# A change to a kernel

A Trainium2 kernel in Tile for eight cores. Each change is traced through the code before it is run; then its result is given, and at the end why.

## The inputs

From the reference program:

~~~python
D_MODEL = 1024
BATCH = 1
SEQ = 1024
DEPTH = 1
POOL_WINDOWS = (2, 4, 8, 16)
POOL_GROUPS = len(POOL_WINDOWS)
POOL_GROUP_DIM = D_MODEL // 8
POOL_WIDTH = POOL_GROUPS * POOL_GROUP_DIM
SGU_CHUNK = 128
SGU_HEADS = 8
SGU_WIDTH = D_MODEL
SGU_HEAD_DIM = SGU_WIDTH // SGU_HEADS
N_BRANCHES = 2
IN_WIDTH = POOL_WIDTH + 2 * SGU_WIDTH + N_BRANCHES * D_MODEL
SPLITS = (POOL_WIDTH,
          POOL_WIDTH + SGU_WIDTH,
          POOL_WIDTH + 2 * SGU_WIDTH,
          POOL_WIDTH + 2 * SGU_WIDTH + D_MODEL)
N_EXPERTS = 16
CAPACITY_FACTOR = 2
D_EXPERT = 2 * D_MODEL
ALPHA = (2 * DEPTH) ** 0.25
BETA = (8 * DEPTH) ** -0.25
LN_EPS = 1e-5
kernel_name = "hybrid_pool_sgu_ec_moe_deepnorm"
_drawn_inputs = setup_float32
def setup_float32(seed: int = 0) -> dict:
    key = jax.random.key(0)
    ks = jax.random.split(key, 24)
    def nrm(k, shape, scale):
        return jax.random.normal(k, shape, jnp.float32) * scale
    L, D = DEPTH, D_MODEL
    return {
        "x": nrm(ks[0], (BATCH, SEQ, D), 1.0),
        "in_ln_g": 1.0 + nrm(ks[1], (D,), 0.01),
        "in_ln_b": nrm(ks[2], (D,), 0.01),
        "w_in": nrm(ks[3], (L, D, IN_WIDTH), D ** -0.5),
        "b_in": nrm(ks[4], (L, IN_WIDTH), 0.01),
        "pool_w": nrm(ks[5], (L, POOL_GROUPS, POOL_GROUP_DIM, POOL_GROUP_DIM), POOL_GROUP_DIM ** -0.5),
        "pool_scale": 1.0 + nrm(ks[6], (L, POOL_WIDTH), 0.1),
        "sgu_ln_g": 1.0 + nrm(ks[7], (L, SGU_WIDTH), 0.01),
        "sgu_ln_b": nrm(ks[8], (L, SGU_WIDTH), 0.01),
        "sgu_w": nrm(ks[9], (L, SGU_HEADS, SGU_CHUNK, SGU_CHUNK), 0.5 * SGU_CHUNK ** -0.5),
        "sgu_b": 1.0 + nrm(ks[10], (L, SGU_HEADS, SGU_CHUNK), 0.1),
        "p_a": nrm(ks[11], (L, POOL_WIDTH, D), BETA * POOL_WIDTH ** -0.5),
        "p_b": nrm(ks[12], (L, SGU_WIDTH, D), BETA * SGU_WIDTH ** -0.5),
        "w_out": nrm(ks[13], (L, D, D), BETA * D ** -0.5),
        "ln1_g": 1.0 + nrm(ks[14], (L, D), 0.01),
        "ln1_b": nrm(ks[15], (L, D), 0.01),
        "w_router": nrm(ks[16], (L, D, N_EXPERTS), D ** -0.5),
        "w_gate": nrm(ks[17], (L, N_EXPERTS, D, D_EXPERT), D ** -0.5),
        "w_up": nrm(ks[18], (L, N_EXPERTS, D, D_EXPERT), D ** -0.5),
        "w_down": nrm(ks[19], (L, N_EXPERTS, D_EXPERT, D), BETA * D_EXPERT ** -0.5),
        "ln2_g": 1.0 + nrm(ks[20], (L, D), 0.01),
        "ln2_b": nrm(ks[21], (L, D), 0.01),
    }
def setup_float32(seed=0):
    import zlib
    import numpy as np
    out = dict(_drawn_inputs(seed))
    spreads = {}
    factors = {'in_ln_g': 4.703,
     'in_ln_b': 5.425,
     'b_in': 8.0,
     'pool_scale': 3.679,
     'sgu_ln_g': 8.0,
     'sgu_ln_b': 8.0,
     'sgu_b': 4.91,
     'ln1_g': 5.102,
     'ln1_b': 5.657,
     'ln2_g': 5.907,
     'ln2_b': 5.493}
    for name, (base, spread) in spreads.items():
        noise = np.random.default_rng([zlib.crc32(name.encode()), seed]).standard_normal(out[name].shape)
        drawn = base * np.exp(spread * noise) if base else spread * noise
        out[name] = __import__('jax').numpy.asarray(drawn.astype(out[name].dtype))
    for name, factor in factors.items():
        out[name] = (out[name] * factor).astype(out[name].dtype)
    return out
def setup_inputs():
    return {k: jnp.asarray(v).astype(jnp.bfloat16) for k, v in setup_float32(0).items()}
~~~

## The kernel

This version passes the check below. Parts that the changes do not touch are left out, as marked.

~~~python
from contextlib import ExitStack
import numpy as np
import ml_dtypes
import concourse.bass as bass
from concourse import mybir
from concourse.kernels.custom_comms.operand import DstId, remote_transfer
from concourse.libnrt import PhysicalAddress, get_dma_mask_from_physical, logical_to_physical_core_id
F32, BF16, F16 = mybir.dt.float32, mybir.dt.bfloat16, mybir.dt.float16
ALU = mybir.AluOpType
ACT = mybir.ActivationFunctionType
AX = mybir.AxisListType
ALPHA = 2.0 ** 0.25
EPS = 1e-5
GROUPS = [list(range(8))]
NRING = 10
NS = 52
ON_ACT, ON_DVE = (0, 1, 3, 5), (2, 4, 6)
def input_shard_spec():
    ax = ("core_a", "core_b", "hbm")
    return {
        "w_gate": (None, ax, None, None),
        "w_up": (None, ax, None, None),
        "w_down": (None, ax, None, None),
        "p_a": (None, None, "hbm"),
        "p_b": (None, None, "hbm"),
        "sgu_w": (None, "hbm", None, None),
        "sgu_b": (None, "hbm", None),
        "sgu_ln_g": (None, "hbm"),
        "sgu_ln_b": (None, "hbm"),
        "pool_w": (None, "hbm", None, None),
        "pool_scale": (None, "hbm"),
    }
def _tables():
# ... lines 34 to 51 left out
    for R in range(8):
        sel[:, 0, 518 + R] = sum(128 if q in ON_DVE else 64 for q in range(R)) + (448 - 64 * R if R in ON_ACT else 0)
    for c in range(8):
        for e in range(2):
# ... lines 56 to 70 left out
    bf = ml_dtypes.bfloat16
    return square, half, pool, sel.reshape(256, 526).astype(bf), cs.reshape(148, NS).astype(bf)
def kernel(tc, ins, outs):
    nc = tc.nc
    V, S, G, T = nc.vector, nc.scalar, nc.gpsimd, nc.tensor
# ... lines 76 to 84 left out
    with ExitStack() as ctx:
        cp = ctx.enter_context(tc.tile_pool(name="const", bufs=1))
        ring = ctx.enter_context(tc.tile_pool(name="ring", bufs=NRING))
        apool = ctx.enter_context(tc.tile_pool(name="act", bufs=1))
        class AP:
            def tile(self, shape, dt, name, tag=None):
                return apool.tile(shape, dt, name=name, tag=tag or name, bufs={"f4": 3, "c2": 8}.get(tag, 1))
        ap = AP()
        tp = ctx.enter_context(tc.tile_pool(name="tmp", bufs=2))
        pp = ctx.enter_context(tc.tile_pool(name="ps", bufs=8, space=bass.MemoryType.PSUM))
        def bank(shape=(128, 512), dt=F32):
            return pp.tile(list(shape), dt, name="bank", tag="bank")
        wz = cp.tile([128, 128], BF16, name="wz")
        V.memset(wz[:], 0.0)
        def warm(n):
            ps = bank((128, 4, 128))
            for i in range(n):
                T.matmul(ps[:], wz[:], wz[:].rearrange("p (o c) -> p o c", o=1).broadcast_to([128, 4, 128]), start=(i == 0), stop=(i == n - 1))
        warm(12)
        ld = nc.sync.dma_start
        xm = ap.tile([128, 2, 1024], BF16, name="xm", tag="f4")
        xh = ap.tile([32, 1024], BF16, name="xh", tag="c2")
# ... lines 107 to 109 left out
        hf = cp.tile([128, 128], F16, name="hf")
# ... lines 111 to 115 left out
        poolt = ap.tile([128, 1056], F16, name="poolt", tag="pa1")
        prow = ap.tile([1, 1056], F16, name="prow", tag="yb")
        ld(prow[:], pool_d[bass.ds(pid, 1), :])
        cst = cp.tile([74, NS], BF16, name="cst")
        ld(cst[:], cs_d[bass.ds(par * 74, 74), :])
        mhalf = cp.tile([128, 1], F32, name="mhalf")
        G.memset(mhalf[:], -0.5)
        ones16 = cp.tile([128, 128], F16, name="ones16")
        G.memset(ones16[:], 1.0)
        rows = cp.tile([74, 128], BF16, name="rows")
        r0 = 0
        for src in (ins["b_in"][0, :], ins["in_ln_g"][:], ins["in_ln_b"][:], ins["sgu_ln_g"][0, :],
                    ins["pool_scale"][0, :], ins["ln1_g"][0, :], ins["ln1_b"][0, :]):
# ... lines 129 to 131 left out
        sq = cp.tile([128, 256], BF16, name="sq")
        ld(sq[:], square_d[:, :])
        S.preload_act_table(ACT.Gelu_apprx_tanh)
        def kview(src):
            return src.rearrange("(k p) c -> p k c", p=128)
        def slot(dt=BF16):
            return ring.tile([128, 4096], dt, name="wchunk", tag="w")
        def v3(t, o, k, c):
            return t[:, o:o + k * c].rearrange("p (k c) -> p k c", k=k)
        def ldw(dst, src, step=1):
            for k in range(0, src.shape[1], step):
                ld(dst[:, k:k + step, :], src[:, k:k + step, :])
# ... lines 144 to 148 left out
        vbias = cp.tile([1, 512], BF16, name="vbias")
        ld(vbias[:], ins["b_in"][0:1, bass.ds(par * 512 + 1536, 512)])
        ldw(wv[:, 4:8], wvs[:, 4:8], 2)
        sgw = cp.tile([128, 4, 128], BF16, name="sgw")
# ... lines 153 to 156 left out
        sgb = cp.tile([1, 512], BF16, name="sgb")
        ld(sgb[:], ins["sgu_b"][0:1].rearrange("o h p -> o (h p)"))
        bcv = cp.tile([128, 512], BF16, name="bcv")
# ... lines 160 to 166 left out
        pw = cp.tile([128, 2, 128], BF16, name="pw")
        ld(pw[:], ins["pool_w"][0].rearrange("g c d -> c g d"))
        wr = cp.tile([128, 8, 16], BF16, name="wr")
# ... lines 170 to 183 left out
        selt = cp.tile([32, 526], BF16, name="selt")
        ld(selt[:], sel_d[bass.ds(pid * 32, 32), :])
        def cols(t, i):
            return t[:, 512 * i:512 * i + 512]
        srcs = []
        for e in range(2):
# ... lines 190 to 193 left out
        def slabs():
            for i, s_ in enumerate(srcs):
                src = kview(s_)
                dst = v3(slot(), 0, src.shape[1], src.shape[2])
                chunks.append(dst)
                step = (1 if i < 10 else 2) * src.shape[1] // 8
                for k in range(0, src.shape[1], step):
                    yield dst[:, k:k + step, :], src[:, k:k + step, :]
        gen = slabs()
        def pump(n, gate=None):
            for i in range(n):
                nxt = next(gen, None)
                if nxt is None:
                    return
                if i == 0 and gate is not None:
                    V.tensor_copy(nxt[0][:, 0, 0:1], gate)
                ld(*nxt)
        def prefetch(n=1):
            pump(4 * n)
        pump(8 * (NRING - 7))
        ident, iota_row = sq[:, 0:128], sq[:, 128:256]
        id16 = hf[:]
        ones_row = cp.tile([1, 128], BF16, name="ones_row")
        V.memset(ones_row[:], 1.0)
        big = cp.tile([128, 1920], BF16, name="big")
        wcol = cp.tile([128, 2], BF16, name="wcol")
        G.memset(wcol[:, 0:1], -0.5)
        G.memset(wcol[:, 1:2], -1.0)
        str_ = cp.tile([128, 2, 6], F32, name="vstat_r")
        aall = cp.tile([32, 8, 128], BF16, name="aall")
        rall = cp.tile([16, 8, 128], BF16, name="rall")
        hall = [cp.tile([128, 8, 512], F16, name="hall%d" % i) for i in range(2)]
        yall = [[cp.tile([128, 8, 512 // (e + 1)], BF16, name="yall%d%d" % (e, i)) for i in range(2 + e)] for e in range(2)]
        yall[1] += [cp.tile([128, 8, 128], BF16, name="yall1%d" % i) for i in (3, 4)]
        zr = yall[1][0][:, 0:4, :].bitcast(F16).rearrange("p a b -> p (a b)")
        yr = yall[1][1][:, 0:6, :].bitcast(F16).rearrange("p a b -> p (a b)").rearrange("p (j k t) -> p j k t", j=2, k=6)
        shared = [t[:] for t in (str_, aall, rall, *hall, *yall[0], *yall[1])]
        cc = ctx.enter_context(tc.collective(replica_groups=GROUPS, shared_outs=shared, sems=20))
        def pair_send(sem, moves):
            per = 16 // len(moves)
            for arm in tc.SwitchCoreId([mybir.EngineType.Pool], n=128):
                pa = PhysicalAddress.from_phys((int(arm) % 128) ^ 1)
                cc.remote_dma_fused([
                    remote_transfer(dst_ids=[DstId(rid=pa.rid, pnc=pa.pnc)],
                                    dma_engine_mask=((1 << per) - 1) << (per * i),
                                    remote_sem=sem.sem, src=s, dst=d) for i, (d, s) in enumerate(moves)])
        def all_send(sem, dst, src):
            return cc.remote_dma_broadcast_einops(dst[:], src[:], remote_sem=sem, repeat="R p f -> S p R f")
        for i in range(3):
            ps = bank((128, 352))
            T.matmul(ps[:], ones16[0:1, :], prow[:, 352 * i:352 * i + 352], start=True, stop=True)
            S.copy(poolt[:, 352 * i:352 * i + 352], ps[:])
        warm(5)
        pcol_ps = bank((128, NS))
        T.matmul(pcol_ps[:], rows[:], cst[:], start=True, stop=True)
        pcol = cp.tile([128, NS], F32, name="pcol")
        S.copy(pcol[:], pcol_ps[:])
        def add_eps(st, p, n, eps=EPS):
            V.tensor_scalar(st[0:p, 2:3], st[0:p, 2:3], n * eps, None, ALU.add)
        def rstd_of(mv, p):
            r = tp.tile([128, 1], F32, name="rstd")
            G.tensor_tensor(r[0:p], mv[0:p, 1:2], mhalf[0:p], ALU.pow)
            return r
        def ln_stats(x, p, gate=None):
            st = tp.tile([128, 2, 6], F32, name="bnst")
            for i in range(2):
                if gate is not None:
                    V.tensor_copy(st[0:p, i, 0:1], gate[i])
                V.bn_stats(st[0:p, i, :], x[0:p, 512 * i:512 * i + 512])
                if i == 0:
                    add_eps(st[:, 0, :], p, 1024)
            mv = tp.tile([128, 2], F32, name="mv", bufs=3)
            V.bn_aggr(mv[0:p], st[0:p].rearrange("p a b -> p (a b)"))
            return mv, rstd_of(mv, p)
        hT = ap.tile([128, 8, 288], F16, name="hT", tag="hx")
        xn = ap.tile([128, 2, 1024], F16, name="xn", tag="f4")
        xnh = ap.tile([32, 1024], F16, name="xnh", tag="c2")
        def norm_in(j, x, xo, n, gate=None):
            mv, rs = ln_stats(x, n, gate)
            V.tensor_scalar(xo, x, mv[0:n, 0:1], rs[0:n, 0:1], ALU.subtract, ALU.mult)
            for i in range(2):
                ps = bank((128, 4, n), F16)
                for k in range(4):
                    T.transpose(ps[:, k, :], xo[:, 512 * i + 128 * k:512 * i + 128 * k + 128], id16[0:n, 0:n])
                for kk in range(4):
                    k = 4 * i + kk
                    g, b, o = pcol[:, 14 + k:15 + k], pcol[:, 22 + k:23 + k], hT[:, k, 128 * j:128 * j + n]
                    if i == 0:
                        S.activation(o, ps[:, kk, :], ACT.Identity, bias=b, scale=g)
                    else:
                        V.tensor_scalar(o, ps[:, kk, :], g, b, ALU.mult, ALU.add)
            return mv
        def proj_v(j):
            ps = bank()
            for k in range(8):
                T.matmul(ps[:], hT[:, k, 128 * j:128 * j + 128], wv[:, k, :], start=(k == 0), stop=False)
            T.matmul(ps[:], ones_row[:], vbias[:], start=False, stop=True)
            S.activation(gv[:, j, :], ps[:], ACT.Gelu_apprx_tanh)
            V.bn_stats(vst[:, j, :], gv[:, j, :])
            add_eps(vst[:, j, :], 128, 512)
        gv = ap.tile([128, 2, 512], F32, name="gv", tag="f4")
        vst = ap.tile([128, 2, 6], F32, name="vst")
# ... lines 296 to 298 left out
        wsT = ap.tile([128, 4, 128], BF16, name="wsT")
        ps = bank((128, 4, 128), BF16)
        for j in range(4):
            T.transpose(ps[:, j, :], sgw[:, j, :], ident)
        S.copy(wsT[:].rearrange("q h (x i) -> q i h x", i=4), ps[:].rearrange("q i (h x) -> q i h x", h=4))
        proj_v(1)
        norm_in(2, xh[:], xnh[:], 32, [xn[0:32, 1, 0:1], xn[0:32, 1, 1:2]])
        G.tensor_scalar(pcol[:, 30:36], pcol[:, 30:36], 0.5 / ALPHA, None, ALU.mult)
        pump(9)
        pair_send(cc.sems[0], [(str_[:, 1 - j, :], vst[:, j, :]) for j in range(2)])
        aT = ap.tile([128, 2, 2, 144], F32, name="aT")
        edge = poolt[:, 1024:1056].rearrange("p (j e) -> p j e", j=2)
        for g in range(2):
# ... lines 312 to 314 left out
            b = pcol[:, g:g + 1]
            S.activation(aT[:, g, :, 8:136], ps[:, 0:256].rearrange("p (j t) -> p j t", j=2), ACT.Identity, bias=b)
            halo = ps[:, 256:288].rearrange("p (j t) -> p j t", j=2)
            V.scalar_tensor_tensor(aT[:, g, :, 0:8], halo[:, :, 0:8], b, edge[:, :, 0:8], ALU.add, ALU.mult)
            V.scalar_tensor_tensor(aT[:, g, :, 136:144], halo[:, :, 8:16], b, edge[:, :, 8:16], ALU.add, ALU.mult)
        C = ap.tile([128, 4, 128], F32, name="C", tag="c2")
        ps = bank((128, 4, 128))
# ... lines 322 to 324 left out
        S.mul(C[:], ps[:], 0.5 / ALPHA)
        def projT(dst, w, func, bias, scale=1.0):
            for j in range(4):
                ps = bank((128, 256))
                for k in range(8):
                    T.matmul(ps[:], w[:, k, 128 * j:128 * j + 128], hT[:, k, 0:256], start=(k == 0), stop=(k == 7))
                S.activation(dst[:, j, :], ps[:], func, bias=bias[:, j:j + 1], scale=scale)
        uT = ap.tile([128, 4, 256], F16, name="uT", tag="c2")
        projT(uT, wu, ACT.Gelu_apprx_tanh, pcol[:, 2:6])
        ta = ap.tile([128, 4, 256], F16, name="ta", tag="c2")
        tb = ap.tile([128, 4, 256], F16, name="tb", tag="c2")
# ... lines 336 to 339 left out
        G.affine_select(big[:, 896:1024], big[:, 896:1024], pattern=[[1, 128]], compare_op=ALU.is_ge, fill=-1e-37, base=0, channel_multiplier=-1)
        cc.wait_inc(cc.sems[0], 16, acquire=[str_[:]])
        vn = ap.tile([128, 2, 512], F16, name="vn", tag="c2")
        for j in range(2):
            sa = tp.tile([128, 2, 6], F32, name="vsa")
            V.tensor_copy(sa[:, 0, :], vst[:, j, :])
            V.tensor_copy(sa[:, 1, :], str_[:, j, :])
            mv = tp.tile([128, 2], F32, name="mv", bufs=3)
# ... lines 348 to 350 left out
        y = ap.tile([128, 2, 6, 128], F16, name="y", tag="yb")
        wins = poolt[:, 0:1024].rearrange("p (s j t) -> p s j t", s=4, j=2)
        pa = ap.tile([128, 2, 2, 128], F16, name="pa")
        for g in range(2):
            E = G if g == 0 else V
            sc = ap.tile([128, 3, 2, 144], F32, name="psum%d" % g, tag="f4")
# ... lines 357 to 367 left out
        for j in range(2):
# ... lines 369 to 371 left out
            mt = tp.tile([128, 4, 128], F16, name="mt")
# ... lines 373 to 375 left out
        ps = bank((128, 2, 2, 128))
# ... lines 377 to 381 left out
        slot_col = cp.tile([128, 1], F32, name="slot_col")
        iota_ps = bank((128, 128), BF16)
        T.transpose(iota_ps[:], iota_row, ident)
        V.tensor_copy(slot_col[:], iota_ps[:, 0:1])
        projT(tb, wgb, ACT.Tanh, pcol[:, 10:14], 0.5)
        wexp = ap.tile([128, 1], F32, name="wexp")
        S.activation(wexp[:], tb[:, 3, 255:256], ACT.Exp)
        mg = ap.tile([128, 2, 4, 128], F16, name="mg", tag="c2")
        mps = [bank((128, 2, 2, 128)) for c in range(4)]
        for c in range(4):
# ... lines 392 to 394 left out
            for k in range(4):
                T.matmul(mps[c][:, 1], wpb[:, k, cs], y[:, :, k, :], start=False, stop=False)
        cc.wait_inc(cc.sems[1], 16, acquire=[yall[1][1][:]])
        zp = [bank(), bank()]
        zs = ap.tile([128, 1024], F16, name="zs", tag="c2")
        def send_part(c):
            for i in range(2):
                T.matmul(zp[i][:], mg[:, 1, c, :], wo[:, c, 512 * i:512 * i + 512], start=(c == 0), stop=(c == 3))
        for c in range(4):
# ... lines 404 to 408 left out
            t1 = tp.tile([128, 2, 128], F32, name="t1", tag="th")
            t2 = tp.tile([128, 2, 128], F32, name="t2", tag="sg")
# ... lines 411 to 417 left out
        send_part(3)
        S.copy(zs[:, 0:512], zp[0][:])
        V.tensor_copy(zs[:, 512:1024], zp[1][:])
        pair_send(cc.sems[2], [(zr, zs[:])])
        lrow = [tp.tile([1, 1024], BF16, name="lrow", tag="th"), tp.tile([1, 1024], BF16, name="lrow", tag="sg")]
        for t, nm in zip(lrow, ("ln2_g", "ln2_b")):
            ld(t[:], ins[nm][0:1, :])
        pump(8 * 6 - 9, zs[:, 1023:1024])
        wrg = ap.tile([128, 8, 16], F16, name="wrg")
        lb = ap.tile([128, 8, 128], F16, name="lb", tag="c2")
# ... lines 428 to 431 left out
        for i in range(2):
            for k in range(4):
                T.matmul(z[i][:], mg[:, 0, k, :], wo[:, k, 512 * i:512 * i + 512], start=(k == 0), stop=False)
            for k in range(4):
                T.matmul(z[i][:, 128 * k:128 * k + 128], hT[:, 4 * i + k, 0:128], id16, start=False, stop=False)
        pump(8)
        cps = bank((128, 32))
# ... lines 439 to 442 left out
        csc = ap.tile([128, 32], F32, name="csc")
        S.copy(csc[:], cps[:])
        cc.wait_inc(cc.sems[2], 16, acquire=[yall[1][0][:]])
        zst = ap.tile([128, 2, 6], F32, name="zst")
        zc = ap.tile([128, 1024], F16, name="zc", tag="c2")
        for i in range(2):
            T.matmul(z[i][:], id16, zr[:, 512 * i:512 * i + 512], start=False, stop=True)
        warm(2)
        V.bn_stats(zst[:, 0, :], z[0][:])
        add_eps(zst[:, 0, :], 128, 1024, EPS / ALPHA ** 2)
        S.copy(zc[:, 512:1024], z[1][:])
        S.copy(zc[:, 0:512], z[0][:])
        V.bn_stats(zst[:, 1, :], z[1][:])
        zT = ap.tile([128, 8, 128], F16, name="zT", tag="c2")
        for i in (1, 0):
            ps = bank((128, 4, 128), F16)
            for k in range(4):
                T.transpose(ps[:, k, :], zc[:, 512 * i + 128 * k:512 * i + 128 * k + 128], id16)
            S.copy(zT[:, 4 * i:4 * i + 4, :], ps[:])
        warm(2)
        mv = tp.tile([128, 2], F32, name="mv", bufs=3)
        V.bn_aggr(mv[:], zst[:].rearrange("p a b -> p (a b)"))
        rs = rstd_of(mv, 128)
        nb = ap.tile([128, 1], F32, name="nb")
        V.scalar_tensor_tensor(nb[:], mv[:, 0:1], -1.0, rs[:], ALU.mult, ALU.mult)
        nrm = ap.tile([128, 1024], F16, name="nrm", tag="c2")
        lt = ap.tile([128, 16], F32, name="lt")
        V.scalar_tensor_tensor(lt[:], csc[:, 0:16], nb[:], csc[:, 16:32], ALU.mult, ALU.add)
        lps = bank((128, 16))
        for k in range(8):
            T.matmul(lps[:], zT[:, k, :], wrg[:, k, :], start=(k == 0), stop=(k == 7))
        warm(4)
        def row_bc(row, i):
            ps = bank()
            T.matmul(ps[:], ones_row[:], row[:, 512 * i:512 * i + 512], start=True, stop=True)
            return ps
        bcp = [row_bc(lrow[0], i) for i in range(2)]
        lg = ap.tile([128, 16], F32, name="lg")
        V.scalar_tensor_tensor(lg[:], lps[:], rs[:], lt[:], ALU.mult, ALU.add)
        S.activation(nrm[:, 0:512], z[0][:], ACT.Identity, bias=nb[:], scale=rs[:])
        nmax = ap.tile([128, 1], F32, name="nmax")
        V.tensor_reduce(nmax[:], lg[:], AX.X, ALU.max, negate=True)
        ex = ap.tile([128, 16], F32, name="ex")
        es = ap.tile([128, 1], F32, name="es")
        S.activation(ex[:], lg[:], ACT.Exp, bias=nmax[:], accum_out=es[:])
        nbx = ap.tile([128, 1], F32, name="nbx")
        G.tensor_scalar(nbx[:], es[:], 0.0, nb[:], ALU.mult, ALU.add)
        S.activation(nrm[:, 512:1024], z[1][:], ACT.Identity, bias=nbx[:], scale=rs[:])
        nT = ap.tile([128, 8, 128], F16, name="nT", tag="c2")
        for i in range(2):
            ps = bank((128, 4, 128), F16)
            for k in range(4):
                T.transpose(ps[:, k, :], nrm[:, 512 * i + 128 * k:512 * i + 128 * k + 128], id16)
            S.copy(nT[:, 4 * i:4 * i + 4, :], ps[:])
        er = ap.tile([128, 1], F32, name="er")
        V.reciprocal(er[:], es[:])
        aff = ap.tile([128, 16], F32, name="aff")
        V.tensor_scalar(aff[:], ex[:], er[:], 1e-30, ALU.mult, ALU.max)
        a12 = ap.tile([128, 32], BF16, name="a12")
        V.tensor_scalar(a12[:, 0:16], ex[:], er[:], 1e-30, ALU.mult, ALU.max)
        res = ap.tile([128, 16], F32, name="res")
        V.scalar_tensor_tensor(res[:], a12[:, 0:16], 128.0, aff[:], ALU.mult, ALU.add)
        V.scalar_tensor_tensor(a12[:, 16:32], a12[:, 0:16], -129.0, res[:], ALU.mult, ALU.add)
        ps = bank((32, 128), BF16)
        T.transpose(ps[:], a12[:], ident)
        arow = ap.tile([32, 128], BF16, name="arow")
        V.tensor_copy(arow[:], ps[:])
        i0 = all_send(cc.sems[3], aall, arow)
        i1 = [all_send(cc.sems[(4, 16)[i]], hall[i], nrm[:, 512 * i:512 * i + 512]) for i in range(2)]
        bcp += [row_bc(lrow[1], i) for i in range(2)]
        warm(5)
        bc2 = {}
        for j, nm in enumerate(("ln2_g", "ln2_b")):
            bc2[nm] = ap.tile([128, 1024], BF16, name="bc_" + nm, tag="c2")
            S.copy(bc2[nm][:, 0:512], bcp[2 * j][:])
            V.tensor_copy(bc2[nm][:, 512:1024], bcp[2 * j + 1][:])
        cc.wait_inc(cc.sems[3], i0, acquire=[aall[:]])
        aflat = aall[:].rearrange("p a b -> p (a b)")
        P = ap.tile([128, 2, 8, 128], F16, name="P", tag="f4")
        rank = [ap.tile([128, 8], F32, name="rank%d" % e) for e in range(2)]
        nacol = ap.tile([128, 8, 2], F32, name="nacol")
        acol_ps = bank((128, 8, 6))
        signs = [ap.tile([128, 2, 8], F32, name="signs%d" % e) for e in range(2)]
        diag = [ap.tile([128, 8], F32, name="diag%d" % e) for e in range(2)]
# ... lines 527 to 529 left out
        abc1 = ap.tile([128, 1024], F32, name="abc1", tag="pa1")
        def ranks1(c):
            R, Q = (6, 7, 5, 4)[c], c
            for h, lo, hi, sc in ((0, 0, 128 * R, 1.0 + 2.0 ** -18), (1, 128 * R + 128, 1024, 1.0 - 2.0 ** -18)):
                if hi > lo:
                    cmp = tp.tile([128, 896], BF16, name="cmpa")
                    S.activation(cmp[:, 0:hi - lo], abc1[:, lo:hi], ACT.Sign, bias=nacol[:, R, 1:2], scale=sc,
                                 accum_out=signs[1][:, h, R:R + 1])
            for q, lo, hi in ((R, R, R + 1), (Q, 0, 8)):
                cmp = tp.tile([128, 1024], BF16, name="cmpd")
                V.scalar_tensor_tensor(cmp[:, 0:128 * (hi - lo)], abc1[:, 128 * lo:128 * hi], nacol[:, q, 1:2],
                                       big[:, 896 - 128 * (q - lo):][:, 0:128 * (hi - lo)], ALU.add, ALU.is_gt,
                                       accum_out=(diag[1] if q == R else rank[1])[:, q:q + 1])
            V.tensor_scalar(P[:, 1, Q, :], iota_row, rank[1][:, Q:Q + 1], None, ALU.is_equal)
            if c == 3:
                sm = ap.tile([128, 4], F32, name="sm")
                V.tensor_tensor(sm[:], signs[1][:, 0, 4:8], signs[1][:, 1, 4:8], ALU.add)
                V.tensor_scalar(sm[:], sm[:], 0.5, 448.0, ALU.mult, ALU.add)
                V.tensor_tensor(rank[1][:, 4:8], sm[:], diag[1][:, 4:8], ALU.add)
                for R in range(4, 8):
                    V.tensor_scalar(P[:, 1, R, :], iota_row, rank[1][:, R:R + 1], None, ALU.is_equal)
        def ranks(e):
            abc = ap.tile([128, 1024], F32, name="abc0", tag="hx")
            for i in range(2):
                ps = bank()
                T.matmul(ps[:], selt[:, 128 * e:128 * e + 128], aflat[:, 512 * i:512 * i + 512], start=True, stop=True)
                if i == 0:
                    S.copy(abc[:, 0:512], ps[:])
                else:
                    V.tensor_copy(abc[:, 512:1024], ps[:])
            if e == 0:
                for R in range(8):
                    T.matmul(acol_ps[:, R, :], aall[:, R, :], selt[:, 256:262], start=True, stop=True)
                S.copy(nacol[:], acol_ps[:, :, 4:6])
                aps = [bank(), bank()]
                for i in range(2):
                    T.matmul(aps[i][:], selt[:, 128:256], aflat[:, 512 * i:512 * i + 512], start=True, stop=True)
                warm(4)
            sg, dg = signs[e], diag[e]
            cnt = [bank((128, 8)), bank((128, 8))]
            for i, (lo, hi) in enumerate(((0, 3), (3, 8))):
                T.matmul(cnt[i][:, lo:hi], ones_row[:], selt[0:1, 518 + lo:518 + hi], start=True, stop=False)
            def beaten(R, cmp):
                for J in range(R + 1, 8):
                    T.matmul(cnt[J >= 3][:, J:J + 1], cmp[:, 128 * (J - R - 1):128 * (J - R)], wcol[:, (R in ON_DVE) * 1:(R in ON_DVE) + 1],
                             start=False, stop=(R, J) in ((1, 2), (6, 7)))
                warm(2 - (R > 2))
            def on_dve(R, n):
                cmp = tp.tile([128, 1024], BF16, name="cmpd")
                V.scalar_tensor_tensor(cmp[:, 0:n], abc[:, 128 * R:128 * R + n], nacol[:, R, e:e + 1], big[:, 896:896 + n],
                                       ALU.add, ALU.is_gt, accum_out=dg[:, R:R + 1])
                return cmp[:, 128:]
            def on_act(R):
                cmp = tp.tile([128, 896], BF16, name="cmpa")
                S.activation(cmp[:, 0:896 - 128 * R], abc[:, 128 * R + 128:1024], ACT.Sign, bias=nacol[:, R, e:e + 1],
                             scale=1.0 - 2.0 ** -18, accum_out=sg[:, 0, R:R + 1])
                return cmp
            def finish(lo, hi):
                rk = rank[e][:, lo:hi]
                V.scalar_tensor_tensor(rk, sg[:, 0, lo:hi], 0.5, cnt[lo >= 3][:, lo:hi], ALU.mult, ALU.add)
                V.tensor_tensor(rk, rk, dg[:, lo:hi], ALU.add)
                for R in range(lo, hi):
                    V.tensor_scalar(P[:, e, R, :], iota_row, rank[e][:, R:R + 1], None, ALU.is_equal)
            a0, d2 = on_act(0), on_dve(2, 768)
            on_dve(0, 128)
            on_dve(1, 128)
            beaten(0, a0)
            a1 = on_act(1)
            beaten(1, a1)
            beaten(2, d2)
            d4, a3 = on_dve(4, 512), on_act(3)
            finish(0, 3)
            beaten(3, a3)
            beaten(4, d4)
            a5 = on_act(5)
            on_dve(3, 128)
            on_dve(5, 128)
            beaten(5, a5)
            d6 = on_dve(6, 256)
            on_dve(7, 128)
            beaten(6, d6)
            finish(3, 8)
            return aps
        def gather(e):
            pe = [bank((128, 4, 128)), bank((128, 4, 128))]
            for lo, hi in ((0, 3), (3, 8)):
                for i in range(2):
                    if e == 0 and lo == 0:
                        cc.wait_inc(cc.sems[(4, 16)[i]], i1[i], acquire=[hall[i][:]])
                    for R in range(lo, hi):
                        for k in range(4):
                            T.matmul(pe[i][:, k, :], hall[i][:, R, 128 * k:128 * k + 128], P[:, e, R, :],
                                     start=(R + k == 0), stop=(R == 7 and k == 3))
            xeT = ap.tile([128, 8, 128], F16, name="xeT%d" % e, tag="c2")
            for k in range(8):
                g, b = pcol[:, 36 + k:37 + k], pcol[:, 44 + k:45 + k]
                if k < 4:
                    S.activation(xeT[:, k, :], pe[0][:, k, :], ACT.Identity, bias=b, scale=g)
                else:
                    V.tensor_scalar(xeT[:, k, :], pe[1][:, k - 4, :], g, b, ALU.mult, ALU.add)
            return xeT
        rkc = ap.tile([128, 8, 2], BF16, name="rkc")
        rrow = ap.tile([16, 128], BF16, name="rrow")
        PT = ap.tile([128, 2, 8, 128], BF16, name="PT", tag="f4")
        h1T = ap.tile([128, 8, 128], F16, name="h1T", tag="c2")
        def rank_send():
            for e in range(2):
                V.tensor_scalar(rkc[:, :, e], rank[e][:], 200.0, None, ALU.min)
            ps = bank((16, 128), BF16)
            T.transpose(ps[:], rkc[:].rearrange("p a b -> p (a b)"), ident)
            V.tensor_copy(rrow[:], ps[:])
            cc.wait_inc(cc.sems[5], all_send(cc.sems[5], rall, rrow), acquire=[rall[:]])
        def build_pt():
            for k in range(8):
                G.tensor_scalar(h1T[:, k, :], nT[:, k, :], pcol[:, 36 + k:37 + k], pcol[:, 44 + k:45 + k], ALU.mult, ALU.add)
            for e in range(2):
                for i in range(2):
                    ps = bank()
                    T.matmul(ps[:], selt[0:16, 262 + 128 * e:390 + 128 * e],
                             rall[:].rearrange("p a b -> p (a b)")[:, 512 * i:512 * i + 512], start=True, stop=True)
                    V.tensor_scalar(PT[:, e, 4 * i:4 * i + 4, :], ps[:].rearrange("p (a b) -> p a b", a=4), slot_col[:],
                                    None, ALU.is_equal)
        z2 = []
        pieces = [(0, 256), (256, 512), (512, 768), (768, 896), (896, 1024)]
        def combine0(q):
            if q != 1:
                z2.append(bank())
            o, (lo, hi) = z2q(q), pieces[q]
            for R in range(8):
                T.matmul(o, PT[:, 0, R, :], yall[0][lo // 512][:, R, lo % 512:lo % 512 + hi - lo],
                         start=(R == 0 and q != 1), stop=False)
            for k in range(lo // 128, hi // 128):
                T.matmul(o[:, 128 * k - lo:128 * k - lo + 128], h1T[:, k, :], id16, start=False, stop=False)
        def combine1(q):
            for R in range(8):
                T.matmul(z2q(q), PT[:, 1, R, :], yall[1][q][:, R, :], start=False, stop=(R == 7 and q > 0))
        def z2q(q):
            return z2[max(q - 1, 0)][:, 256 if q == 1 else 0:][:, 0:pieces[q][1] - pieces[q][0]]
        def y_send(sem, dst, src):
            cc.wait_inc(cc.sems[sem], all_send(cc.sems[sem], dst, src), acquire=[dst[:]])
        for e in range(2):
            if e == 0:
                aps = ranks(0)
                xe = [gather(0), None]
                V.tensor_copy(abc1[:, 511:513], xe[0][:, 7, 0:2])
                S.copy(abc1[:, 0:512], aps[0][:])
                V.tensor_copy(abc1[:, 512:1024], aps[1][:])
                ahl = ap.tile([128, 8, 2, 2], BF16, name="ahl")
                V.tensor_copy(ahl[:].rearrange("p r e s -> p r (e s)"), acol_ps[:, :, 0:4])
            xeT = xe[e]
            gps = bank((128, 2))
            for R in range(8):
                T.matmul(gps[:], P[:, e, R, :], ahl[:, R, e, :], start=(R == 0), stop=(R == 7))
            gsb = ap.tile([128, 2], F32, name="gsb%d" % e)
            S.mul(gsb[:], gps[:], 0.5 / ALPHA)
            gate = ap.tile([128, 1], F32, name="gate%d" % e)
            G.tensor_tensor(gate[:], gsb[:, 0:1], gsb[:, 1:2], ALU.add)
            c0 = 12 * e
            hid = ap.tile([128, 16, 128], BF16, name="hid%d" % e, tag="f4")
            for c in range(4):
                pg, pu = bank(), bank()
                for (w, p) in ((chunks[c0 + 2 * c], pg), (chunks[c0 + 2 * c + 1], pu)):
                    if c == 0 and p is pg:
                        for k in range(8):
                            for j in range(4):
                                T.matmul(p[:, 128 * j:128 * j + 128], w[:, k, 128 * j:128 * j + 128], xeT[:, k, :],
                                         start=(k + j == 0), stop=(k == 7 and j == 3))
                        continue
                    for j in range(4):
# ... lines 699 to 701 left out
                th = tp.tile([128, 512], F32, name="th", tag="th")
                S.activation(th[:], pg[:], ACT.Tanh, scale=0.5)
                sg = tp.tile([128, 512], F32, name="sg", tag="sg")
                V.scalar_tensor_tensor(sg[:], th[:], 1.0, pg[:], ALU.add, ALU.mult)
                V.tensor_tensor(hid[:, 4 * c:4 * c + 4, :].rearrange("p a b -> p (a b)"), sg[:], pu[:], ALU.mult)
                prefetch(2)
                if e == 0:
                    ranks1(c)
                if e == 1 and c == 0:
                    build_pt()
            if e == 1:
                for q in range(5):
                    combine0(q)
            ye = ap.tile([128, 1024], BF16, name="ye%d" % e, tag="c2")
            for q, (lo, hi) in enumerate(pieces if e else [(256 * i, 256 * i + 256) for i in range(4)]):
                py = bank((128, hi - lo))
                w = chunks[c0 + 8 + lo // 256][:, :, lo % 256:lo % 256 + hi - lo]
                for f in range(16):
                    T.matmul(py[:], hid[:, f, :], w[:, f, :], start=(f == 0), stop=(f == 15))
                if q % 2 == 0:
                    V.tensor_scalar(ye[:, lo:hi], py[:], gate[:], None, ALU.mult)
                else:
                    S.activation(ye[:, lo:hi], py[:], ACT.Copy, scale=gate[:])
                if e == 1:
                    y_send((12, 13, 14, 15, 17)[q], yall[1][q], ye[:, lo:hi])
                elif q == 0:
                    rank_send()
                elif q % 2:
                    y_send(6 + q // 2, yall[0][q // 2], ye[:, 256 * q - 256:256 * q + 256])
            prefetch(4)
            if e == 0:
                xe[1] = gather(1)
        z2st = ap.tile([128, 5, 6], F32, name="z2st")
# ... lines 735 to 737 left out
                V.bn_stats(z2st[:, i, :], z2q(i))
                if i == 0:
                    add_eps(z2st[:, 0, :], 128, 1024, EPS / ALPHA ** 2)
        mv = tp.tile([128, 2], F32, name="mv", bufs=3)
        V.bn_aggr(mv[:], z2st[:].rearrange("p a b -> p (a b)"))
        rs = rstd_of(mv, 128)
        ob = ap.tile([128, 1024], BF16, name="ob", tag="c2")
        on = tp.tile([128, 512], F32, name="on", tag="th")
        om = tp.tile([128, 512], F32, name="om", tag="sg")
        oall = [t[:].bitcast(BF16) for t in hall]
        nm = ap.tile([128, 1], F32, name="nm")
        V.tensor_scalar(nm[:], mv[:, 0:1], -1.0, None, ALU.mult)
        V.scalar_tensor_tensor(om[:], z2[0][:], mv[:, 0:1], bc2["ln2_g"][:, 0:512], ALU.subtract, ALU.mult)
        for q in (2, 3, 4):
            lo, hi = pieces[q]
            S.activation(on[:, lo - 512:hi - 512], z2q(q), ACT.Identity, bias=nm[:])
        for i in range(2):
            cs = slice(256 * i, 256 * i + 256)
            V.scalar_tensor_tensor(ob[:, cs], om[:, cs], rs[:, 0:1], bc2["ln2_b"][:, cs], ALU.mult, ALU.add)
        V.tensor_tensor(on[:], on[:], bc2["ln2_g"][:, 512:1024], ALU.mult)
        V.scalar_tensor_tensor(ob[:, 512:1024], on[:], rs[:, 0:1], bc2["ln2_b"][:, 512:1024], ALU.mult, ALU.add)
        parts = [(0, 0, 256, (8, 9)), (0, 256, 512, (18, 19)), (1, 512, 1024, (10, 11))]
        for arm in tc.SwitchCoreId([mybir.EngineType.Pool], n=256):
# ... lines 761 to 763 left out
            pa = PhysicalAddress.from_phys(t)
            for i, lo, hi, sem in parts if r else ():
                cc.remote_dma_fused([
                    remote_transfer(dst_ids=[DstId(rid=pa.rid, pnc=pa.pnc)], dma_engine_mask=m,
                                    remote_sem=cc.sems[sem[r // 4]].sem, src=ob[:, lo:hi],
                                    dst=oall[i][:, r, lo - 512 * i:hi - 512 * i])])
        for arm in tc.SwitchCoreId([mybir.EngineType.Pool, mybir.EngineType.SP], n=256):
            if arm.logical % 8 == 0:
                for i in range(2):
                    ld(outs[0][0, 0:128, 512 * i:512 * i + 512], ob[:, 512 * i:512 * i + 512])
                for i, lo, hi, sem in parts:
                    o = oall[i][:, :, lo - 512 * i:hi - 512 * i]
                    for f in range(2):
                        a = (1, 4)[f]
                        cc.wait_inc(cc.sems[sem[f]], (48, 32)[f], acquire=[o[:, a:4 * f + 4, :]])
                        ld(outs[0][0, 128 * a:512 * f + 512, lo:hi].rearrange("(r p) d -> p r d", p=128), o[:, a:4 * f + 4, :])
~~~

## The check

Each version is built for the chip and then run in the instruction-level simulator with its race detector on. The run must end, and the outputs must be finite and agree with the reference within bounds. A version can fail by a data race, a semaphore race, a deadlock, NaN or inf, wrong values, a read of memory that it has not written, or a refusal by the build. The simulator fills memory that was never written with NaN and refuses most reads of bytes that still belong to an earlier tile. Tile gives a tile its slot at its first write; tiles of one tag take their slots in the order in which the code first writes them, while other ready work may be reordered; a deadlock over slots is found when the kernel is built.

## Change 1, to the kernel above

~~~diff
--- before.py
+++ after.py
@@ -14,7 +14,7 @@
 GROUPS = [list(range(8))]
 NRING = 10
 NS = 52
-ON_ACT, ON_DVE = (0, 1, 3, 5), (2, 4, 6)
+ON_ACT, ON_DVE = (0, 1, 3, 5, 6), (2, 4)
 def input_shard_spec():
     ax = ("core_a", "core_b", "hbm")
     return {
@@ -222,7 +222,7 @@
         str_ = cp.tile([128, 2, 6], F32, name="vstat_r")
         aall = cp.tile([32, 8, 128], BF16, name="aall")
         rall = cp.tile([16, 8, 128], BF16, name="rall")
-        hall = [cp.tile([128, 8, 512], F16, name="hall%d" % i) for i in range(2)]
+        hall = [cp.tile([128, 8, n], F16, name="hall%d" % n) for n in (384, 640)]
         yall = [[cp.tile([128, 8, 512 // (e + 1)], BF16, name="yall%d%d" % (e, i)) for i in range(2 + e)] for e in range(2)]
         yall[1] += [cp.tile([128, 8, 128], BF16, name="yall1%d" % i) for i in (3, 4)]
         zr = yall[1][0][:, 0:4, :].bitcast(F16).rearrange("p a b -> p (a b)")
@@ -471,15 +471,17 @@
         lps = bank((128, 16))
         for k in range(8):
             T.matmul(lps[:], zT[:, k, :], wrg[:, k, :], start=(k == 0), stop=(k == 7))
-        warm(4)
+        warm(6)
         def row_bc(row, i):
             ps = bank()
             T.matmul(ps[:], ones_row[:], row[:, 512 * i:512 * i + 512], start=True, stop=True)
             return ps
-        bcp = [row_bc(lrow[0], i) for i in range(2)]
         lg = ap.tile([128, 16], F32, name="lg")
         V.scalar_tensor_tensor(lg[:], lps[:], rs[:], lt[:], ALU.mult, ALU.add)
-        S.activation(nrm[:, 0:512], z[0][:], ACT.Identity, bias=nb[:], scale=rs[:])
+        S.activation(nrm[:, 0:384], z[0][:, 0:384], ACT.Identity, bias=nb[:], scale=rs[:])
+        def hall_send(i):
+            return all_send(cc.sems[(4, 16)[i]], hall[i], nrm[:, (0, 384)[i]:(384, 1024)[i]])
+        i1 = [hall_send(0)]
         nmax = ap.tile([128, 1], F32, name="nmax")
         V.tensor_reduce(nmax[:], lg[:], AX.X, ALU.max, negate=True)
         ex = ap.tile([128, 16], F32, name="ex")
@@ -487,13 +489,8 @@
         S.activation(ex[:], lg[:], ACT.Exp, bias=nmax[:], accum_out=es[:])
         nbx = ap.tile([128, 1], F32, name="nbx")
         G.tensor_scalar(nbx[:], es[:], 0.0, nb[:], ALU.mult, ALU.add)
+        S.activation(nrm[:, 384:512], z[0][:, 384:512], ACT.Identity, bias=nbx[:], scale=rs[:])
         S.activation(nrm[:, 512:1024], z[1][:], ACT.Identity, bias=nbx[:], scale=rs[:])
-        nT = ap.tile([128, 8, 128], F16, name="nT", tag="c2")
-        for i in range(2):
-            ps = bank((128, 4, 128), F16)
-            for k in range(4):
-                T.transpose(ps[:, k, :], nrm[:, 512 * i + 128 * k:512 * i + 128 * k + 128], id16)
-            S.copy(nT[:, 4 * i:4 * i + 4, :], ps[:])
         er = ap.tile([128, 1], F32, name="er")
         V.reciprocal(er[:], es[:])
         aff = ap.tile([128, 16], F32, name="aff")
@@ -508,9 +505,15 @@
         arow = ap.tile([32, 128], BF16, name="arow")
         V.tensor_copy(arow[:], ps[:])
         i0 = all_send(cc.sems[3], aall, arow)
-        i1 = [all_send(cc.sems[(4, 16)[i]], hall[i], nrm[:, 512 * i:512 * i + 512]) for i in range(2)]
-        bcp += [row_bc(lrow[1], i) for i in range(2)]
-        warm(5)
+        i1.append(hall_send(1))
+        bcp = [row_bc(lrow[j], i) for j in range(2) for i in range(2)]
+        nT = ap.tile([128, 8, 128], F16, name="nT", tag="c2")
+        for i in range(2):
+            ps = bank((128, 4, 128), F16)
+            for k in range(4):
+                T.transpose(ps[:, k, :], nrm[:, 512 * i + 128 * k:512 * i + 128 * k + 128], id16)
+            S.copy(nT[:, 4 * i:4 * i + 4, :], ps[:])
+        warm(3)
         bc2 = {}
         for j, nm in enumerate(("ln2_g", "ln2_b")):
             bc2[nm] = ap.tile([128, 1024], BF16, name="bc_" + nm, tag="c2")
@@ -573,7 +576,7 @@
                 for J in range(R + 1, 8):
                     T.matmul(cnt[J >= 3][:, J:J + 1], cmp[:, 128 * (J - R - 1):128 * (J - R)], wcol[:, (R in ON_DVE) * 1:(R in ON_DVE) + 1],
                              start=False, stop=(R, J) in ((1, 2), (6, 7)))
-                warm(2 - (R > 2))
+                warm((2, 2, 1, 1, 0, 0, 0)[R])
             def on_dve(R, n):
                 cmp = tp.tile([128, 1024], BF16, name="cmpd")
                 V.scalar_tensor_tensor(cmp[:, 0:n], abc[:, 128 * R:128 * R + n], nacol[:, R, e:e + 1], big[:, 896:896 + n],
@@ -589,7 +592,7 @@
                 V.scalar_tensor_tensor(rk, sg[:, 0, lo:hi], 0.5, cnt[lo >= 3][:, lo:hi], ALU.mult, ALU.add)
                 V.tensor_tensor(rk, rk, dg[:, lo:hi], ALU.add)
                 for R in range(lo, hi):
-                    V.tensor_scalar(P[:, e, R, :], iota_row, rank[e][:, R:R + 1], None, ALU.is_equal)
+                    (G if R == 2 else V).tensor_scalar(P[:, e, R, :], iota_row, rank[e][:, R:R + 1], None, ALU.is_equal)
             a0, d2 = on_act(0), on_dve(2, 768)
             on_dve(0, 128)
             on_dve(1, 128)
@@ -602,24 +605,36 @@
             beaten(3, a3)
             beaten(4, d4)
             a5 = on_act(5)
-            on_dve(3, 128)
-            on_dve(5, 128)
             beaten(5, a5)
-            d6 = on_dve(6, 256)
-            on_dve(7, 128)
-            beaten(6, d6)
+            gather_part(0, 0, 3)
+            for R in (3, 5, 6, 7):
+                on_dve(R, 128)
+            beaten(6, on_act(6))
             finish(3, 8)
+            gather_part(1, 0, 3)
+            for i in range(2):
+                gather_part(i, 3, 8)
             return aps
+        def gatherer(e):
+            pe = [bank((128, 4, 128)), bank((128, 4, 128))]
+            def part(i, lo, hi):
+                if e == 0 and lo == 0:
+                    for j in range(i + 1):
+                        cc.wait_inc(cc.sems[(4, 16)[j]], i1[j], acquire=[hall[j][:]])
+                for R in range(lo, hi):
+                    for k in range(4 * i, 4 * i + 4):
+                        h = hall[k > 2]
+                        kk = k - 3 * (k > 2)
+                        T.matmul(pe[i][:, k % 4, :], h[:, R, 128 * kk:128 * kk + 128], P[:, e, R, :],
+                                 start=(R + k % 4 == 0), stop=(R == 7 and k % 4 == 3))
+            return pe, part
         def gather(e):
-            pe = [bank((128, 4, 128)), bank((128, 4, 128))]
-            for lo, hi in ((0, 3), (3, 8)):
+            if e:
+                pe, part = gatherer(1)
                 for i in range(2):
-                    if e == 0 and lo == 0:
-                        cc.wait_inc(cc.sems[(4, 16)[i]], i1[i], acquire=[hall[i][:]])
-                    for R in range(lo, hi):
-                        for k in range(4):
-                            T.matmul(pe[i][:, k, :], hall[i][:, R, 128 * k:128 * k + 128], P[:, e, R, :],
-                                     start=(R + k == 0), stop=(R == 7 and k == 3))
+                    part(i, 0, 8)
+            else:
+                pe = pe0
             xeT = ap.tile([128, 8, 128], F16, name="xeT%d" % e, tag="c2")
             for k in range(8):
                 g, b = pcol[:, 36 + k:37 + k], pcol[:, 44 + k:45 + k]
@@ -669,6 +684,7 @@
             cc.wait_inc(cc.sems[sem], all_send(cc.sems[sem], dst, src), acquire=[dst[:]])
         for e in range(2):
             if e == 0:
+                pe0, gather_part = gatherer(0)
                 aps = ranks(0)
                 xe = [gather(0), None]
                 V.tensor_copy(abc1[:, 511:513], xe[0][:, 7, 0:2])
@@ -744,7 +760,7 @@
         ob = ap.tile([128, 1024], BF16, name="ob", tag="c2")
         on = tp.tile([128, 512], F32, name="on", tag="th")
         om = tp.tile([128, 512], F32, name="om", tag="sg")
-        oall = [t[:].bitcast(BF16) for t in hall]
+        oall = [t[:] for t in yall[0]]
         nm = ap.tile([128, 1], F32, name="nm")
         V.tensor_scalar(nm[:], mv[:, 0:1], -1.0, None, ALU.mult)
         V.scalar_tensor_tensor(om[:], z2[0][:], mv[:, 0:1], bc2["ln2_g"][:, 0:512], ALU.subtract, ALU.mult)
~~~

### Trace

1. Hunks in order.
   - `ON_ACT`/`ON_DVE`: row block 6 moves to the scalar engine. This touches `sel` columns 518-525 and the `wcol` choice.
   - `hall`: widths become 384 and 640, F16.
   - `warm(6)`. The `lrow[0]` rows move later. `nrm` is written as 0:384, 384:512 and 512:1024, and `hall_send(0)` is issued early on sem 4.
   - The `nT` block moves below the sends, `hall_send(1)` uses sem 16, and `bcp` is built in one line.
   - `beaten` warms by a table that ends in zeros.
   - `finish` builds `P` for R = 2 on the Pool engine.
   - `ranks` interleaves `gather_part` calls. `gather` splits into `gatherer`/`part`, with waits on sems 4 and 16.
   - `pe0, gather_part` are created before `ranks(0)`.
   - `oall` becomes views of `yall[0]`.

2. Do the rank constants follow block 6? For R = 6 the printed formula gives 64·4 + 128·2 = 512, plus 448 − 384 = 64, so 576. For R = 7 it is 64·5 + 128·2 = 576. Both are multiples of 64 and exact in BF16. `_tables` is partly left out, but this line is printed and reads the new tuples.
   `on_act(6)` writes `cmp[:, 0:128]` from `abc[:, 896:1024]`, and its accumulator goes to `sg[:, 0, 6]`. `beaten(6)` picks `wcol` column 0 (−0.5), matching the weight of 64. `on_dve(6, 128)` supplies the diagonal alone, where 256 columns formerly held the tail as well. Each pair is counted once. The stop at (6, 7) is still the last matmul into `cnt[1]`.

3. The zero entries of `warm`: R = 4, 5, 6 call `bank()` with no matmul. A tile takes its slot at its first write, and these have none, so no bank is taken.

4. Sends. `hall_send(0)` reads `nrm[:, 0:384]`, written by the activation just above it. `hall_send(1)` reads 384:1024, covered by the two later activations (384:512 and 512:1024). Widths 384 and 640 match the destinations, and the total per partition stays 8·1024·2 bytes. The `c2` first-write order remains `nrm`, `nT`, the two `bc2`, `xeT0`. The four `bcp` banks plus two for `nT` fit eight, with both `z` banks done after the last `nrm` activation.

5. `P` for R = 2 on Pool: `iota_row`, `rank[e]` and `P` are all in SBUF, so the rule that GpSimd cannot touch PSUM is not broken. The rank is finished by the vector engine before it, and Tile orders that pair.

6. PSUM during the interleave. At `gather_part(0, 0, 3)` the live banks are `acol_ps`, two `aps`, `cnt[1]` and `pe[0]`; `cnt[0]` ends with `finish(0, 3)`. With `pe[1]` and one warm bank the count is seven at most. The start flag falls on R = 0, k % 4 = 0 once per bank; later columns find their bits cleared and overwrite. The stop is at R = 7, k % 4 = 3. The groups sit in separate banks, so interleaving them loses no bits.

7. Does each matmul wait for the half of `hall` that it reads? The lines are
   `for j in range(i + 1): cc.wait_inc(cc.sems[(4, 16)[j]], i1[j], acquire=[hall[j][:]])` and
   `for k in range(4 * i, 4 * i + 4): h = hall[k > 2]`.
   First call, i = 0, R 0 to 2: `range(1)` waits for sem 4 and acquires `hall[0]` only. Then k = 0, 1, 2 read `hall[0]` at columns 0, 128 and 256. At k = 3, `k > 2` holds, so the operand is `hall[1][:, R, 0:128]`, with kk = 0. That slice is filled by peers through sem 16, with `nrm` columns 384 to 511.
   Its wait stands only in the call with i = 1, which the code places after `finish(3, 8)`. Three such reads, R = 0, 1 and 2, precede it.

8. Could something else order those reads behind sem 16? `P[:, 0, R, :]` depends on `aall`, hence on sem 3. That send is issued before `hall_send(1)` on each core. Even a reverse issue order would give nothing, since the Trainium skill's DMA page says that completion is not ordered between DMAs and that only the full semaphore count tells that data has landed. Sem 4 covers the earlier 384-column send alone.
   The later acquire of `hall[1]` cannot help reads that the code puts before it; no local instruction fills `hall[1]` ahead of them. The remote writes and the PE reads are therefore unordered on every schedule. If the bytes are late, the reads also return unfilled memory; if they are early, the pair is still unordered.

9. The second wait on sem 4: i = 1 runs j = 0 and 1, so sem 4 is waited on again for `i1[0]`. If `wait_inc` counts a further increase, no sender supplies one and the core stops; if it compares with a total, it passes at once. The helper is not printed, so this stays open. It lies after the read in step 7 either way.

10. Middle and last trips: `part(0, 3, 8)` comes after the sem 16 wait and is ordered. i = 1 reads k = 4 to 7 as kk = 1 to 4, columns 128 to 639 of 640, in bounds. `gather(1)` comes later still and needs no wait. `pe0` is bound before `gather(0)` reads it.

11. `oall` on `yall[0]`: could peers' results land on core 0 while `combine0` still reads? A peer's `ob` needs all five `yall[1]` pieces from core 0. Those follow `py` matmuls written after `combine0`. The Trainium skill's tensor engine page says matmuls complete in program order, so the code's order closes this. The scheduler may reorder ready work, though the first writes of the `z2` banks precede those of `py`. Shapes are [128, 8, 512] BF16, and the slices 0:256, 256:512 and 0:512 fit.

12. Weighing. The k = 3 read of `hall[1]` in step 7 has no ordering with the remote write that fills it; it is certain and comes first. The repeated wait of step 9 could stop the core but is later and unproved. A read of memory that it has not written would be a consequence of the same missing wait if timing is unkind. The forecast is a data race on `hall[1]` in `gather_part(0, 0, 3)`.

Verdict before the run: it fails with a data race (chance of passing: 5 in 100).

### Result

The version failed with a data race.

~~~text
concourse.bass_interp.WorkerRaceCondition: Worker process crashed during simulation: 1 (exit code 1), 2 (exit code 1), 3 (exit code 1), 4 (exit code 1), 5 (exit code 1), 6 (exit code 1), 7 (exit code 1), 8 (exit code 1)
Worker 1 raised bass_rust.RaceCondition: Multi-core race on hall640_252: prior op issued by core 0, current op issued by core 0 (detected on core 0)
READ(hall640_252) without proper synchronization with prior op WRITE(hall640_252) that updates collective_16_88 to 2, but this READ only waited on collective_16_88 >= 0.
Prior Instruction I-1310 :  PL RemoteDMABroadcastHostgenTriggerAnt wait:S[Activation_88]>=45 out=[dt.float16@hall640_252_set:[[5120, 128], [1, 5120]]] in=[dt.float16@nrm_1264_set+384:[[1024, 128], [1, 640]]] contiguous_bytes=1280 remote_sem=117 remote_sem_name=collective_16_88 local_sem_update=SyncUpdate(sync_type='semaphore', id=143, ant_name='DMAHOSTGEN2_88', update_mode='sem-add-imm', update_value=16, update_reg=None) src_stride_d=0 src_stride_i=262144 src_stride_j=0 dst_stride_s=1280 dst_stride_i=262144 dst_stride_j=0 dim_i=128 dim_j=1 dst_shared=False cce=0 cce_dtype=0 replica_group_size= [cut]
Current Instruction I-4490 :  PE Ldweights wait:S[DMAHOSTGEN2_88]>=32 in=[dt.float16@hall640_252_set:[[5120, 128], [1, 128]]] tile_size=(128, 128) tile_position=(0, 0)  layer=timed_kernel
Prior Instruction Traceback:
File "kernel.py", line 508, in kernel
i1.append(hall_send(1))
File "kernel.py", line 483, in hall_send
return all_send(cc.sems[(4, 16)[i]], hall[i], nrm[:, (0, 384)[i]:(384, 1024)[i]])
File "kernel.py", line 241, in all_send
return cc.remote_dma_broadcast_einops(dst[:], src[:], remote_sem=sem, repeat="R p f -> S p R f")
~~~

## Trying a fix

Step 7 found it: the PE Ldweights on hall640_252 is the k = 3 read, having waited for collective_16_88 >= 0, while hall_send(1) raises it to 2. Sem 16 must be declared before that read, and the sem 4 count of step 9 only once, since its repeat never arrives.

~~~diff
--- before.py
+++ after.py
@@ -619,6 +619,6 @@
             pe = [bank((128, 4, 128)), bank((128, 4, 128))]
             def part(i, lo, hi):
-                if e == 0 and lo == 0:
-                    for j in range(i + 1):
+                if e == 0 and i == 0 and lo == 0:
+                    for j in range(2):
                         cc.wait_inc(cc.sems[(4, 16)[j]], i1[j], acquire=[hall[j][:]])
                 for R in range(lo, hi):
~~~

The first call now declares each semaphore once and before any read of its half: k = 0 to 2 depend on sem 4 alone, k = 3 on sem 16. No peer's hall_send(1) needs a later gather, so no circular wait appears. PSUM use is unchanged. The remaining risk is a fault the race hid, chiefly the reuse of yall[0] for the results, which rests on combine0 preceding the py matmuls. A pass is likely. Chance of passing: 83 in 100.

The patched version passed the check.

The run confirms that the patch cures the fault: the k = 3 reads now wait for sem 16, and those of `hall[0]` for sem 4 alone. In `gather_part(0, 0, 3)` the k = 3 matmuls can hold later PE work, such as the R = 1 matmuls on `hall[0]` and `beaten(6)`, until sem 16. Another cure for the race would be to move those matmuls behind the acquire of `hall[1]` that followed `finish(3, 8)`; a place after `finish(3, 8)` but before that acquire would not do. The repeated count was mended in the same hunk, so its harm is not proven alone; the patched version was not run on a chip.

## Why change 1 failed

The deciding rule is that `cc.wait_inc` by default executes nothing, and of this core's accesses of its `acquire=` buffers only the later ones wait, so an acquire placed after a read gives that read no order. Before the change, `gather` read `hall[i]` only for bank i, after its own wait.

On a chip the fault would do harm too: I-4490's wait does not include the count that shows the eight cores' writes have landed, and the DMA page of the Trainium skill makes the full completion count the sign of landed data, so `P` could be multiplied with stale columns (not run).

The trace in hindsight. Step 7 decided it. Step 8 is false in "no local instruction fills `hall[1]` ahead of them": this core's own I-1310 writes it and adds 2 of sem 16's 16, and that is the reported pair. Step 7's "filled by peers" omits that sender for the same reason. Step 9's doubt is settled by the helper's meaning: a second call announces another 16 on sem 4, 32 in all, while eight senders supply 16, so a hang is likely (that fault was not run alone). The patched version announces each of the two counts once. No verdict rested on left-out lines; the `sel` sums, 576 and 576, recount correctly.

To carry over. When a received buffer is split at a new column, recompute for each loop trip which part it indexes and check that this part was acquired earlier in code order. Check also that each announced count is announced once.
